# A change to a kernel

A Trainium2 kernel in Tile for eight cores. Each change is traced through the code before it is run; then its result is given, and at the end why.

## The inputs

From the reference program:

~~~python
D_MODEL = 1024
BATCH = 1
SEQ = 256
DEPTH = 2
N_MIXERS = 2
N_HEADS = 16
HEAD_DIM = D_MODEL // N_HEADS
FOX_Q_BLOCK = 128
MOBA_BLOCK = 256
MOBA_TOP_K = 3
MOBA_Q_CHUNK = 32
REL_BUCKETS = 32
REL_MAX_DIST = 128
D_FF = ((8 * D_MODEL // 3 + 255) // 256) * 256
PLE_DIM = 256
RMS_EPS = 1e-6
N_FOX = (DEPTH + 1) // 2
N_MOBA = DEPTH // 2
kernel_name = "hybrid_fox_moba_t5bias_swiglu_ple"
_drawn_inputs = setup_float32
def setup_float32(seed: int = 0) -> dict:
    key = jax.random.key(0)
    ks = jax.random.split(key, 20)
    f32 = jnp.float32
    D, H = D_MODEL, N_HEADS
    res_scale = (2.0 * DEPTH) ** -0.5
    def nrm(k, shape, scale):
        return jax.random.normal(k, shape, f32) * scale
    return {
        "x": nrm(ks[0], (BATCH, SEQ, D), 1.0),
        "p": nrm(ks[1], (DEPTH, BATCH, SEQ, PLE_DIM), 1.0),
        "attn_norm_g": 1.0 + nrm(ks[2], (DEPTH, D), 0.02),
        "fox_w_in": nrm(ks[3], (N_FOX, D, 3 * D + H), D ** -0.5),
        "fox_b_f": 2.0 + nrm(ks[4], (N_FOX, H), 0.5),
        "fox_w_o": nrm(ks[5], (N_FOX, D, D), D ** -0.5 * res_scale),
        "moba_w_in": nrm(ks[6], (N_MOBA, D, 3 * D), D ** -0.5),
        "moba_w_o": nrm(ks[7], (N_MOBA, D, D), D ** -0.5 * res_scale),
        "rel_bias_table": nrm(ks[8], (REL_BUCKETS, H), 0.5),
        "ffn_norm_g": 1.0 + nrm(ks[9], (DEPTH, D), 0.02),
        "ffn_w_in": nrm(ks[10], (DEPTH, D, 2 * D_FF), D ** -0.5),
        "ffn_w_out": nrm(ks[11], (DEPTH, D_FF, D), D_FF ** -0.5 * res_scale),
        "ple_norm_g": 1.0 + nrm(ks[12], (DEPTH, D), 0.02),
        "ple_w_gate": nrm(ks[13], (DEPTH, D, D), D ** -0.5),
        "ple_w_up": nrm(ks[14], (DEPTH, PLE_DIM, D), PLE_DIM ** -0.5 * res_scale),
        "final_norm_g": 1.0 + nrm(ks[15], (D,), 0.02),
    }
def setup_float32(seed=0):
    import zlib
    import numpy as np
    out = dict(_drawn_inputs(seed))
    spreads = {}
    factors = {'attn_norm_g': 7.763, 'ffn_norm_g': 5.152, 'ple_norm_g': 8.0, 'final_norm_g': 2.865}
    for name, (base, spread) in spreads.items():
        noise = np.random.default_rng([zlib.crc32(name.encode()), seed]).standard_normal(out[name].shape)
        drawn = base * np.exp(spread * noise) if base else spread * noise
        out[name] = __import__('jax').numpy.asarray(drawn.astype(out[name].dtype))
    for name, factor in factors.items():
        out[name] = (out[name] * factor).astype(out[name].dtype)
    return out
def setup_inputs():
    return {k: jnp.asarray(v).astype(jnp.bfloat16) for k, v in setup_float32(0).items()}
~~~

## The kernel

This version passes the check below.

~~~python
import math
import numpy as np
import ml_dtypes
import concourse.bass as bass
from concourse import mybir
BF = mybir.dt.bfloat16
F32 = mybir.dt.float32
HF = mybir.dt.float16
FSC = 2.0 ** -6
USC = 2.0 ** -4
I32 = mybir.dt.int32
ACT = mybir.ActivationFunctionType
ALU = mybir.AluOpType
AX = mybir.AxisListType
CORES = ("core_a", "core_b", "hbm")
NEG = -1.0e30
EPS = 1e-6
def input_shard_spec():
    return {
        "p": (None, None, CORES, None),
        "fox_b_f": (None, CORES),
        "rel_bias_table": (None, CORES),
        "ffn_w_out": (None, CORES, None),
        "fox_w_o": (None, CORES, None),
        "moba_w_o": (None, CORES, None),
    }
def _buckets(n):
    n = np.asarray(n)
    nf = np.maximum(n, 1).astype(np.float32)
    large = 16 + (np.log(nf / np.float32(16)) / np.float32(math.log(8.0)) * np.float32(16)).astype(np.int32)
    large = np.minimum(large, 31)
    return np.where(n < 16, n, large)
def _consts():
    p = np.arange(128)
    ident = np.eye(128)
    flip = ident[::-1]
    ones = np.full((128, 128), USC * USC / 1024.0)
    tri = (p[:, None] <= p[None, :]).astype(np.float64)
    cum = np.concatenate([tri, np.ones((128, 128))], axis=1)
    epsr = np.full((128, 32), EPS * 1024 / 128).astype(ml_dtypes.bfloat16).astype(np.float64)
    epsr[127] = EPS * 1024 - epsr[:127].sum(0)
    mask = np.concatenate([np.zeros((128, 128)), np.where(p[:, None] >= p[None, :], 0.0, NEG)], axis=1)
    sel = (p[:, None] // 4 == np.arange(32)[None, :]).astype(np.float64)
    onehot = np.zeros((128, 256))
    onehot[_buckets(255 - np.arange(256)), np.arange(256)] = 1.0
    return (np.concatenate([ident, ones, epsr], axis=1).astype(ml_dtypes.bfloat16),
            np.concatenate([cum, mask], axis=1).astype(ml_dtypes.bfloat16),
            np.concatenate([flip, onehot, sel], axis=1).astype(ml_dtypes.bfloat16))
class Cut:
    def __init__(self, n):
        self.n = (n, 8 - n)
        self.blk = (slice(0, n), slice(n, 8))
        self.col = (slice(0, n * 32), slice(n * 32, 256))
    def loc(self, k):
        return (0, k) if k < self.n[0] else (1, k - self.n[0])
    def last(self, k):
        return k in (self.n[0] - 1, 7)
U, H = Cut(3), Cut(4)
F = H
def kernel(tc, ins, outs):
    nc = tc.nc
    out = outs[0]
    pid = nc.partition_id()
    groups = [list(range(8))]
    pe, dve, act, pool_e = nc.tensor, nc.vector, nc.scalar, nc.gpsimd
    SYNC = mybir.DependencyInfo(mybir.DependencyClass.Sync, mybir.DependencyReason.DATA)
    with (
        tc.sbuf_pool(name="w", bufs=1) as wp,
        tc.sbuf_pool(name="s", bufs=1) as sp,
        tc.sbuf_pool(name="t", bufs=2) as tp_,
        tc.psum_pool(name="ps", bufs=1) as pp,
        tc.tile_pool(name="dr", bufs=1, space=bass.MemoryType.DRAM) as dp,
    ):
        cnt = [0]
        def sb(shape, dt, name, pool=sp):
            cnt[0] += 1
            return pool.tile(shape, dt, name=f"{name}_{cnt[0]}", tag=f"{name}_{cnt[0]}")
        def tmp(shape, dt, name):
            cnt[0] += 1
            return tp_.tile(shape, dt, name=f"{name}_{cnt[0]}", tag=name)
        def one(shape, dt, name):
            cnt[0] += 1
            return sp.tile(shape, dt, name=f"{name}_{cnt[0]}", tag=name)
        def ps(bank):
            cnt[0] += 1
            return pp.tile([128, 512], F32, name=f"ps_{cnt[0]}", tag=f"bank{bank}")
        uall = [None] + [[sb([128, 8, n, 32], HF, "uall") for n in U.n] for _ in range(3)]
        rall = [None] + [sb([128, 8, 32], F32, "rall") for _ in range(3)]
        oall = [[sb([128, 8, n * 32], HF, "oall") for n in U.n] for _ in range(2)]
        fall = [[sb([128, 8, n * 32], HF, "fall") for n in F.n] for _ in range(2)]
        yall = [sb([64, 8, 256], BF, "yall") for _ in range(2)]
        n_sems = 3 * 3 + 4 + 4 + 2
        c0 = sb([128, 288], BF, "c0", wp)
        c1 = sb([128, 512], BF, "c1", wp)
        c2 = sb([128, 416], BF, "c2", wp)
        t0, t1_, t2_ = _consts()
        d0 = nc.inline_tensor(t0, name="ctab0")
        d1 = nc.inline_tensor(t1_, name="ctab1")
        d2 = nc.inline_tensor(t2_, name="ctab2")
        xs = sb([32, 1024], BF, "xs", wp)
        xf = sb([128, 2, 1024], BF, "xf", wp)
        gla = sb([16, 128], BF, "gla", wp)
        glb = sb([40, 128], BF, "glb", wp)
        prow = sb([32, 2, 256], BF, "prow", wp)
        bfb = sb([128, 2], BF, "bfb", wp)
        rtab = sb([32, 2], BF, "rtab", wp)
        win = [sb([128, 8, 386], BF, "win", wp), sb([128, 8, 384], BF, "win", wp)]
        wo = [sb([128, 1024], BF, "wo", wp) for _ in range(2)]
        wf = [sb([128, 8, 704], BF, "wf", wp) for _ in range(2)]
        wfo = [sb([128, 3, 1024], BF, "wfo", wp) for _ in range(2)]
        wg = [sb([128, 8, 1024], BF, "wg", wp) for _ in range(2)]
        wu = [sb([128, 2, 1024], BF, "wu", wp) for _ in range(2)]
        ld = nc.sync
        gate_on = [None]
        def load(dst, src):
            d = ld.dma_start(out=dst, in_=src)
            if gate_on[0] is not None:
                tc.add_manual_dep(d.ins, gate_on[0].ins.name, SYNC, reason="load window")
            return d
        def w_win(l, parts):
            src = ins["fox_w_in" if l == 0 else "moba_w_in"][0].rearrange("(k p) n -> p k n", p=128)
            for s, f in parts:
                k = f * 4
                load(win[l][:, k:k + 4, s * 128:(s + 1) * 128], src[:, k:k + 4, bass.ds(pid * 128 + s * 1024, 128)])
        def w_f():
            src = ins["fox_w_in"][0].rearrange("(k p) n -> p k n", p=128)
            with nc.allow_non_contiguous_dma(reason="two gate columns"):
                load(win[0][:, :, 384:386], src[:, :, bass.ds(pid * 2 + 3072, 2)])
        def w_rows(t, src, ks):
            v = src.rearrange("(k p) n -> p k n", p=128)
            for k in ks:
                load(t[:, k, :], v[:, k, :])
        def w_wo(l):
            load(wo[l][:, :], ins["fox_w_o" if l == 0 else "moba_w_o"][0])
        def w_wf(l, parts, n=8):
            src = ins["ffn_w_in"][l].rearrange("(k p) n -> p k n", p=128)
            chunks = [(s, k) for s in parts for k in range(0, 8, 2)]
            for s, k in (chunks[:n] if n > 0 else chunks[-n:]):
                load(wf[l][:, k:k + 2, s * 352:(s + 1) * 352], src[:, k:k + 2, bass.ds(pid * 352 + s * 2816, 352)])
        def w_wfo(l, ks):
            so = ins["ffn_w_out"][l]
            for k in ks:
                if k < 2:
                    load(wfo[l][:, k, :], so[k * 128:(k + 1) * 128, :])
                else:
                    load(wfo[l][0:96, 2, :], so[256:352, :])
        def w_wg(l, ks):
            w_rows(wg[l], ins["ple_w_gate"][l], ks)
        def w_wu(l):
            w_rows(wu[l], ins["ple_w_up"][l], (0, 1))
        def vec(t):
            return t.rearrange("l (k p) -> (l k) p", p=128)
        ld.dma_start(out=xf[:, 0, :], in_=ins["x"][0][0:128, :])
        act.dma_start(out=c0[:], in_=d0[:, :])
        act.dma_start(out=gla[:], in_=vec(ins["attn_norm_g"][:, :]))
        act.dma_start(out=xf[:, 1, :], in_=ins["x"][0][128:256, :])
        w_win(0, ((0, 0), (0, 1)))
        w_f()
        ld.dma_start(out=bfb[:], in_=ins["fox_b_f"][0:1, :].to_broadcast([128, 2]))
        w_win(0, ((1, 0), (1, 1)))
        load(c1[:], d1[:, :])
        w_win(0, ((2, 0), (2, 1)))
        ld.dma_start(out=xs[:], in_=ins["x"][0][bass.ds(pid * 32, 32), :])
        load(c2[:], d2[:, :])
        w_wo(0)
        w_wf(0, (0, 1))
        w_wfo(0, range(3))
        ident = c0[:, 0:128]
        ones = c0[:, 128:256]
        epsr = c0[:, 256:288]
        cum = c1[:, 0:256]
        mask = c1[:, 256:512]
        flip = c2[:, 0:128]
        onehot = c2[0:32, 128:384]
        sel = c2[:, 384:416]
        act.preload_act_table_set("natural_log_exp_and_others")
        junk_w = sb([128, 512], BF, "junk", wp)
        pool_e.memset(junk_w[:], 0.0)
        one1 = sb([128, 64], BF, "one1")
        pool_e.memset(one1[:], 1.0)
        epsb = sb([128, 1], F32, "epsb")
        pool_e.memset(epsb[:], EPS * USC * USC)
        e0 = sb([128, 1], F32, "e0")
        pool_e.memset(e0[:], 0.0)
        pool_e.memset(e0[0:1, :], 1.0)
        brow = sb([2, 384], BF, "brow")
        pool_e.memset(brow[:, 256:384], NEG)
        pool_e.dma_start(out=glb[0:16, :], in_=vec(ins["ffn_norm_g"][:, :]))
        pool_e.dma_start(out=glb[16:32, :], in_=vec(ins["ple_norm_g"][:, :]))
        pool_e.dma_start(out=glb[32:40, :], in_=ins["final_norm_g"][:].rearrange("(k p) -> k p", p=128))
        pool_e.dma_start(out=prow[:], in_=ins["p"][:, 0].rearrange("l r c -> r l c"))
        pool_e.dma_start(out=rtab[:], in_=ins["rel_bias_table"][:, :])
        def warm(n):
            junk = ps(7)
            for _ in range(n):
                pe.matmul(junk[:], lhsT=junk_w[:, 0:128], rhs=junk_w[:], start=True, stop=True)
        ET = mybir.EngineType
        COL = (slice(0, 128), slice(128, 256))
        def row3(ap):
            return ap.rearrange("p (k r) -> p k r", r=32)
        def gcol(gi, f, tab, c):
            return tab[:, gi, c.blk[f]].unsqueeze(2).to_broadcast([128, c.n[f], 32])
        def eps_row():
            m = ps(6)
            pe.matmul(m[:, 0:32], lhsT=ones, rhs=epsr, start=True, stop=False)
            return m
        def add_squares(m, sq, ks=range(8)):
            for k in ks:
                i = pe.matmul(m[:, 0:32], lhsT=ones, rhs=sq[:, k, :], start=False, stop=(k == 7))
            return i
        last_y = [None]
        def rsqrt_terms(m, n=32):
            x = m[:, 0:n]
            y = tmp([128, n], F32, f"ny{n}")
            a = tmp([128, n], F32, f"na{n}")
            b = tmp([128, n], F32, f"nb{n}")
            dve.tensor_scalar(y[:].bitcast(I32), x.bitcast(I32), -0.5, float(0x5F111100), op0=ALU.mult, op1=ALU.add)
            dve.tensor_tensor(a[:], y[:], y[:], op=ALU.mult)
            dve.tensor_tensor(a[:], a[:], x, op=ALU.mult)
            dve.scalar_tensor_tensor(b[:], a[:], -2.25330587, a[:], op0=ALU.add, op1=ALU.mult)
            return y, b
        RQ = 2.28251924
        def rsqrt(m, n=32):
            y, b = rsqrt_terms(m, n)
            last_y[0] = dve.scalar_tensor_tensor(y[:], b[:], RQ, y[:], op0=ALU.add, op1=ALU.mult)
            return y
        with tc.manual_schedule(engines={ET.PE, ET.DVE, ET.Activation, ET.Pool}), \
                tc.collective(replica_groups=groups, sems=n_sems,
                              shared_outs=[t[:] for t in (*sum(uall[1:], []), *rall[1:], *sum(oall, []), *sum(fall, []), *yall)]) as cc:
            sem_i = [0]
            def gather(dst, src):
                s = cc.sems[sem_i[0]]
                sem_i[0] += 1
                inc = cc.remote_dma_broadcast_einops(dst, src, remote_sem=s, repeat="R p f -> S p R f")
                cc.wait_inc(s, inc, acquire=[dst])
            def alltoall(dst, src):
                s = cc.sems[sem_i[0]]
                sem_i[0] += 1
                inc = cc.remote_dma_broadcast_einops(dst, src, remote_sem=s, rearrange="R p S f -> S p R f")
                cc.wait_inc(s, inc, acquire=[dst])
            def send_u(i, f, hg):
                gather(uall[i][f][:].rearrange("p R k r -> p R (k r)"), hg[:].rearrange("p k r -> p (k r)"))
            def publish(i, srcs, gi, tab):
                for f in range(2):
                    hg = tmp([128, U.n[f], 32], HF, f"hg{U.n[f]}")
                    last = dve.tensor_tensor(hg[:], row3(srcs[f]), gcol(gi, f, tab, U), op=ALU.mult)
                    send_u(i, f, hg)
                return last
            def hilo(srcs, scale):
                hh = one([128, 256], BF, "hh")
                hl = one([128, 256], BF, "hl")
                for f in range(2):
                    act.activation(hh[:, U.col[f]], srcs[f], ACT.Copy, scale=scale)
                for f in range(2):
                    if scale == 1.0:
                        pool_e.tensor_tensor(hl[:, U.col[f]], srcs[f], hh[:, U.col[f]], op=ALU.subtract)
                    else:
                        dve.scalar_tensor_tensor(hl[:, U.col[f]], srcs[f], scale, hh[:, U.col[f]], op0=ALU.mult, op1=ALU.subtract)
                return hh, hl
            def start_sum(banks, res, c):
                o = [ps(b) for b in banks]
                for f in range(2):
                    for i in range(2):
                        pe.matmul(o[f][:, 0:c.n[f] * 32], lhsT=ident, rhs=res[i][:, c.col[f]], start=(i == 0), stop=False)
                return o
            def add_partials(o, parts, f, c):
                for R in range(8):
                    i = pe.matmul(o[f][:, 0:c.n[f] * 32], lhsT=ident, rhs=parts[f][:, R, :], start=False, stop=(R == 7))
                return i
            fs_last = [None]
            def partial_out(fs, oc, src, c, on_act):
                f, i = c.loc(oc)
                dst = fs[f][:, :, i, :]
                srcv = src[:, 0:256].rearrange("p (S r) -> p S r", S=8)
                if on_act:
                    fs_last[0] = act.copy(dst, srcv)
                else:
                    fs_last[0] = dve.tensor_copy(dst, srcv)
            def partial_tiles(name, c):
                return [sp.tile([128, 8, n, 32], HF, name=f"{name}{f}", tag=f"fs{c.n[0]}{f}") for f, n in enumerate(c.n)]
            def send_partial(dst, fs, f):
                alltoall(dst[f][:], fs[f][:].rearrange("p S k r -> p S (k r)"))
            gt = sb([128, 7, 8], F32, "gt")
            gt64 = sb([128, 7, 8], F32, "gt64")
            xb = [[ps(1), ps(2)], [ps(4), ps(5)]]
            u0 = sp.tile([128, 8, 256], HF, name="u0", tag="u0")
            ssq = [sb([128, 1], F32, "ssq") for _ in range(2)]
            junk_s = [one([128, 1024], BF, f"junk_s{t}") for t in range(2)]
            gp = ps(6)
            warm(3)
            for t in range(2):
                for k in range(8):
                    if t == 0 and k == 4:
                        pe.matmul(gp[:, 0:16], lhsT=gla[:, :], rhs=ident[0:16, 0:16], start=True, stop=True)
                    c = (k % 4) * 128
                    pe.matmul(xb[t][k // 4][:, c:c + 128], lhsT=xf[:, t, k * 128:(k + 1) * 128], rhs=ident, start=True, stop=True)
            dve.scalar_tensor_tensor(junk_s[0][:], xf[:, 0, :], 1.0, xf[:, 0, :], op0=ALU.mult, op1=ALU.mult, accum_out=ssq[0][:])
            act.mul(gt[:, 0:2].rearrange("p a k -> p (a k)"), gp[:, 0:16], USC)
            def evac_x(t, b):
                ks = slice(4 * b, 4 * b + 4)
                if (t, b) == (0, 1):
                    for k in range(4):
                        act.activation(u0[:, 4 + k, COL[t]], xb[t][1][:, k * 128:(k + 1) * 128], ACT.Copy, scale=gt[:, 0, 4 + k:5 + k])
                else:
                    dve.tensor_tensor(u0[:, ks, COL[t]], xb[t][b][:].rearrange("p (k t) -> p k t", k=4),
                                      gt[:, 0, ks].unsqueeze(2).to_broadcast([128, 4, 128]), op=ALU.mult)
            evac_x(0, 0)
            evac_x(0, 1)
            lnx = sb([128, 2], F32, "lnx")
            rcol0 = sb([128, 2], F32, "rcol0")
            act.activation(junk_s[1][:], xf[:, 1, :], ACT.Square, accum_out=ssq[1][:])
            for t in range(2):
                act.activation(lnx[:, t:t + 1], ssq[t][:], ACT.Ln, bias=epsb[:], scale=USC * USC / 1024.0)
            act.activation(rcol0[:], lnx[:], ACT.Exp, scale=-0.5)
            evac_x(1, 0)
            evac_x(1, 1)
            warm(2)
            ident32 = sb([128, 128], F32, "ident32", wp)
            pool_e.tensor_copy(ident32[:], ident)
            raf0 = sb([128, 256], F32, "raf0")
            rp0 = ps(6)
            def spread_rstd0():
                for t in range(2):
                    pe.matmul(rp0[:, t * 128:(t + 1) * 128], lhsT=rcol0[:, t:t + 1].to_broadcast([128, 128]), rhs=ident32[:], start=True, stop=True)
            pTs = [sb([128, 2, 32], BF, "pT") for _ in range(2)]
            btile = sb([128, 2, 256], BF, "btile", wp)
            res = None
            for l in range(2):
                ua = uall[2 * l]
                raf = raf0[:] if l == 0 else rall[2][:].rearrange("p R r -> p (R r)")
                qp, kp, vp = ps(1), ps(2), ps(3)
                lg = [[ps(0), ps(6)], [ps(4), ps(5)]]
                if l == 1:
                    uc = [sp.tile([128, U.n[f], 256], HF, name=f"uc_{f}", tag=f"uc{f}") for f in range(2)]
                    for f in range(2):
                        dve.tensor_copy(uc[f][:].rearrange("p k (R r) -> p R k r", R=8), ua[f][:])
                def piece(k):
                    f, i = U.loc(k)
                    return ua[f][:, :, i, :]
                def mov(k):
                    return u0[:, k, :] if l == 0 else piece(k)
                def stat(k, t):
                    c = slice(t * 128, (t + 1) * 128)
                    return u0[:, k, c] if l == 0 else uc[U.loc(k)[0]][:, U.loc(k)[1], c]
                def proj(o, s, f):
                    for k in range(8)[(U if l else H).blk[f]]:
                        i = pe.matmul(o[:, 0:256], lhsT=win[l][:, k, s * 128:(s + 1) * 128], rhs=mov(k), start=(k == 0), stop=(k == 7))
                    return i
                def vproj(f):
                    for t in range(2):
                        for k in range(8)[(U if l else H).blk[f]]:
                            pe.matmul(vp[:, t * 256:t * 256 + 128], lhsT=stat(k, t), rhs=win[l][:, k, 256:384],
                                      start=(k == 0 and t == 0), stop=(k == 7 and t == 1))
                def split(o, j, sc):
                    full = one([128, 256], F32, f"qf{j}")
                    dve.scalar_tensor_tensor(full[:], o[:, 0:256], sc, raf, op0=ALU.mult, op1=ALU.mult)
                    hi16 = one([128, 256], HF, f"qh{j}")
                    act.copy(hi16[:], full[:])
                    return full, hi16, one([128, 256], HF, f"ql{j}")
                def split_k(o):
                    hi16 = one([128, 256], HF, "qh1")
                    dve.tensor_tensor(hi16[:], o[:, 0:256], raf, op=ALU.mult)
                    full = one([128, 256], F32, "qf1")
                    dve.tensor_tensor(full[:], o[:, 0:256], raf, op=ALU.mult)
                    lo16 = one([128, 256], HF, "ql1")
                    dve.tensor_tensor(lo16[:], full[:], hi16[:], op=ALU.subtract)
                    return full, hi16, lo16
                def split_lo(t):
                    pool_e.tensor_tensor(t[2][:], t[0][:], t[1][:], op=ALU.subtract)
                CS = (slice(0, 128), slice(0, 256))
                def first_terms():
                    for qt in (1, 0):
                        for hh in range(2):
                            if l == 1:
                                pe.matmul(lg[qt][hh][:, CS[qt]], lhsT=flip, rhs=btile[:, hh, (1 - qt) * 128:256], start=True, stop=False)
                            else:
                                pe.matmul(lg[qt][hh][:, CS[qt]], lhsT=ident, rhs=mask[:, (1 - qt) * 128:256], start=True, stop=False)
                if l == 0:
                    rcol = rcol0
                else:
                    rcol = sb([128, 2], F32, "rcol")
                def rcols():
                    rc = ps(7)
                    for t in range(2):
                        pe.matmul(rc[:, t:t + 1], lhsT=raf[:, t * 128:(t + 1) * 128], rhs=e0[:], start=True, stop=True)
                    return rc
                vn = one([128, 2, 128], HF, "vn")
                def vscale():
                    dve.tensor_tensor(vn[:], vp[:].rearrange("p (t c) -> p t c", t=2)[:, :, 0:128],
                                      rcol[:].unsqueeze(2).to_broadcast([128, 2, 128]), op=ALU.mult)
                def logits(qt, a, b, stop):
                    for hh in range(2):
                        r = slice(hh * 64, hh * 64 + 64)
                        pe.matmul(lg[qt][hh][:, CS[qt]], lhsT=a[r, qt * 128:(qt + 1) * 128], rhs=b[r, CS[qt]], start=False, stop=stop)
                if l == 0:
                    proj(qp, 0, 0)
                    proj(qp, 0, 1)
                    fp = ps(3)
                    for t in range(2):
                        for k in range(8):
                            pe.matmul(fp[:, t * 2:t * 2 + 2], lhsT=stat(k, t), rhs=win[0][:, k, 384:386],
                                      start=(k == 0 and t == 0), stop=(k == 7 and t == 1))
                    spread_rstd0()
                    proj(kp, 1, 0)
                    proj(kp, 1, 1)
                    fl = sb([128, 2, 2], F32, "f")
                    for t in range(2):
                        dve.scalar_tensor_tensor(fl[:, t, :], fp[:, t * 2:t * 2 + 2], rcol[:, t:t + 1], bfb[:], op0=ALU.mult, op1=ALU.add)
                    ab = sb([128, 2, 2], F32, "ab")
                    dve.scalar_tensor_tensor(ab[:], fl[:], -1.0, fl[:], op0=ALU.mult, op1=ALU.max)
                    ng = sb([128, 2, 2], F32, "ng")
                    dve.tensor_scalar(ng[:], fl[:], -1.0, 0.0, op0=ALU.mult, op1=ALU.max)
                    e = sb([128, 2, 2], F32, "e")
                    act.copy(raf0[:], rp0[:, 0:256])
                    act.activation(e[:], ab[:], ACT.Exp, scale=-1.0)
                    ln = sb([128, 2, 2], F32, "ln")
                    act.activation(ln[:], e[:], ACT.Ln, bias=1.0)
                    q3 = split(qp, 0, 0.125)
                    sfp = sb([128, 2, 2], F32, "sfp")
                    pool_e.tensor_tensor(sfp[:], ln[:], ng[:], op=ALU.add)
                    hi = sb([128, 2, 2], BF, "hi")
                    pool_e.tensor_copy(hi[:], sfp[:])
                    lo = sb([128, 2, 2], BF, "lo")
                    pool_e.tensor_tensor(lo[:], sfp[:], hi[:], op=ALU.subtract)
                    split_lo(q3)
                    k3 = split_k(kp)
                    first_terms()
                    (_, qh, ql), (_, kh, kl) = q3, k3
                    for v in (hi, lo):
                        for qt in (1, 0):
                            for hh in range(2):
                                for t in range(qt + 1):
                                    dst = slice(t * 128, CS[qt].stop)
                                    pe.matmul(lg[qt][hh][:, dst], lhsT=v[:, t, hh:hh + 1].to_broadcast([128, 128]),
                                              rhs=cum[:, 0:dst.stop - dst.start], start=False, stop=False)
                    for qt in (1, 0):
                        logits(qt, qh, kh, False)
                    for qt in (1, 0):
                        logits(qt, ql, kh, False)
                        logits(qt, qh, kl, True)
                    vproj(0)
                    vproj(1)
                else:
                    proj(qp, 0, 0)
                    proj(kp, 1, 0)
                    proj(qp, 0, 1)
                    q3 = split(qp, 0, 0.125)
                    proj(kp, 1, 1)
                    split_lo(q3)
                    k3 = split_k(kp)
                    rc = rcols()
                    first_terms()
                    (_, qh, ql), (_, kh, kl) = q3, k3
                    for qt in (1, 0):
                        logits(qt, qh, kh, False)
                    vproj(0)
                    for qt in (1, 0):
                        logits(qt, ql, kh, False)
                        logits(qt, qh, kl, True)
                    vproj(1)
                mx = sb([128, 4], F32, "mx")
                P = [[one([128, 128 + 128 * qt], HF, f"P{qt}{i}") for i in range(2)] for qt in range(2)]
                T = [[one([128, 128 + 128 * qt], HF, f"T{qt}{i}") for i in range(2)] for qt in range(2)]
                pT_ = [[ps(4), ps(5)], [ps(1), ps(2)]]
                def rowmax(qt, hh):
                    i = qt * 2 + hh
                    dve.tensor_reduce(mx[:, i:i + 1], lg[qt][hh][:, CS[qt]], axis=AX.X, op=ALU.max, negate=True)
                def expo(qt, hh):
                    i = qt * 2 + hh
                    act.activation(P[qt][hh][:], lg[qt][hh][:, CS[qt]], ACT.Exp, bias=mx[:, i:i + 1])
                def flip_p(qt, hh):
                    for t in range(qt + 1):
                        pe.matmul(pT_[qt][hh][:, t * 128:(t + 1) * 128], lhsT=P[qt][hh][:, t * 128:(t + 1) * 128], rhs=ident, start=True, stop=True)
                def evac(eng, qt, hh):
                    if eng is act:
                        act.copy(T[qt][hh][:], pT_[qt][hh][:, CS[qt]])
                    else:
                        dve.tensor_copy(T[qt][hh][:], pT_[qt][hh][:, CS[qt]])
                op = [ps(1), ps(3)]
                rb = [ps(2), ps(0)]
                def headmm(o, qt, w):
                    for hh in range(2):
                        for t in range(qt + 1):
                            pe.matmul(o[qt][hh * 64:hh * 64 + 64, 0:128], lhsT=one1[:] if w is None else w[:, t, hh * 64:hh * 64 + 64],
                                      rhs=T[qt][hh][:, t * 128:(t + 1) * 128], start=(t == 0), stop=(t == qt))
                def pv():
                    for o, w in ((rb, None), (op, vn)):
                        for qt in (1, 0):
                            headmm(o, qt, w)
                oT = one([128, 256], HF, "oT")
                lsum = [one([128, 128], F32, f"lsum{t}") for t in range(2)]
                rinv = [one([128, 128], F32, f"rinv{t}") for t in range(2)]
                def finish_o():
                    for qt in (1, 0):
                        act.activation(lsum[qt][:], rb[qt][:, 0:128], ACT.Ln)
                    for qt in (1, 0):
                        act.activation(rinv[qt][:], lsum[qt][:], ACT.Exp, scale=-1.0)
                        dve.tensor_tensor(oT[:, COL[qt]], op[qt][:, 0:128], rinv[qt][:], op=ALU.mult)
                if l == 1:
                    dve.tensor_copy(rcol[:], rc[:, 0:2])
                for qt in (1, 0):
                    for hh in range(2):
                        rowmax(qt, hh)
                        expo(qt, hh)
                vscale()
                flip_p(1, 0)
                flip_p(1, 1)
                flip_p(0, 0)
                flip_p(0, 1)
                evac(dve, 1, 0)
                evac(act, 1, 1)
                evac(dve, 0, 0)
                evac(act, 0, 1)
                pv()
                finish_o()
                if l == 0:
                    xp = ps(6)
                    pe.matmul(xp[:, 256:296], lhsT=glb[:, :], rhs=ident[0:40, 0:40], start=True, stop=True)
                    for i in range(4):
                        pe.matmul(xp[:, 296 + i * 32:328 + i * 32], lhsT=prow[:, i // 2, (i % 2) * 128:(i % 2) * 128 + 128],
                                  rhs=ident[0:32, 0:32], start=True, stop=True)
                    for k in range(8):
                        pe.matmul(xp[:, k * 32:(k + 1) * 32], lhsT=xs[:, k * 128:(k + 1) * 128], rhs=ident[0:32, 0:32], start=True, stop=True)
                    hrow = one([128, 256], F32, "hrow")
                    act.copy(hrow[:], xp[:, 0:256])
                    for i in range(2):
                        act.copy(pTs[i][:].rearrange("p b r -> p (b r)"), xp[:, 296 + i * 64:360 + i * 64])
                    act.mul(gt[:, 2:7].rearrange("p a k -> p (a k)"), xp[:, 256:296], USC)
                    pool_e.tensor_scalar(gt64[:], gt[:], 1.0 / FSC, None, op0=ALU.mult)
                    res = (one([128, 256], BF, "hh"), one([128, 256], BF, "hl"))
                    pool_e.tensor_copy(res[0][:], hrow[:])
                    pool_e.tensor_tensor(res[1][:], hrow[:], res[0][:], op=ALU.subtract)
                    warm(2)
                else:
                    warm(3)
                fs = partial_tiles(f"os_{l}", U)
                for oc in range(8):
                    o = ps((0, 3, 4, 5, 6, 7, 1, 2)[oc])
                    pe.matmul(o[:, 0:256], lhsT=wo[l][:, oc * 128:(oc + 1) * 128], rhs=oT[:], start=True, stop=True)
                    partial_out(fs, oc, o, U, oc in (0, 2, 4, 6, 7))
                    if U.last(oc):
                        send_partial(oall[l], fs, U.loc(oc)[0])
                gate_on[0] = fs_last[0]
                if l == 0:
                    w_rows(wu[0], ins["ple_w_up"][0], (0,))
                m = eps_row()
                so = start_sum((0, 3), res, U)
                soh = [so[f][:, 0:U.n[f] * 32] for f in range(2)]
                sq = one([128, 8, 32], BF, "sq")
                if l == 0:
                    bp = ps(4)
                    pe.matmul(bp[0:2, 0:256], lhsT=rtab[:, :], rhs=onehot, start=True, stop=True)
                    act.copy(brow[:, 0:256], bp[0:2, 0:256])
                warm(3)
                for f in range(2):
                    add_partials(so, oall[l], f, U)
                publish(2 * l + 1, soh, 2 + l, gt)
                for f in range(2):
                    act.activation(sq[:, U.blk[f], :], row3(soh[f]), ACT.Square)
                gate_on[0] = add_squares(m, sq)
                w_rows(wu[l], ins["ple_w_up"][l], (1,) if l == 0 else (0,))
                y = rsqrt(m)
                gather(rall[2 * l + 1][:], y[:])
                gate_on[0] = last_y[0]
                if l == 0:
                    w_wg(0, range(8))
                    bdr = dp.tile([2, 384], BF, name="bdr")
                    load(bdr[:, :], brow[:])
                    base = bdr[:, :]
                else:
                    w_rows(wu[1], ins["ple_w_up"][1], (1,))
                    w_wg(1, range(8))
                res = hilo(soh, FSC)
                ua = uall[2 * l + 1]
                raf = rall[2 * l + 1][:].rearrange("p R r -> p (R r)")
                gb = [ps(1), ps(2), ps(4)]
                ub = [ps(5), ps(6), ps(3)]
                def ffn_in(o, s, m, ks):
                    M = 128 if m < 2 else 96
                    c = s * 352 + m * 128
                    for k in ks:
                        i = pe.matmul(o[0:M, 0:256], lhsT=wf[l][:, k, c:c + M], rhs=piece(k), start=(k == 0), stop=(k == 7))
                    return i
                aT = one([128, 3, 256], HF, "aT")
                g1 = [tmp([128, 256], F32, "g1") for _ in range(3)]
                gr = [one([128, 256], F32, f"gr{m}") for m in range(3)]
                def gate_a(m):
                    M = 128 if m < 2 else 96
                    dve.tensor_tensor(g1[m][0:M, :], gb[m][0:M, 0:256], raf[0:M, :], op=ALU.mult)
                def gate_b(m):
                    M = 128 if m < 2 else 96
                    th = tmp([128, 256], F32, "th")
                    act.activation(th[0:M, :], g1[m][0:M, :], ACT.Tanh, scale=0.5)
                    g2 = tmp([128, 256], F32, "g2")
                    pool_e.tensor_tensor(g2[0:M, :], g1[m][0:M, :], raf[0:M, :], op=ALU.mult)
                    dve.scalar_tensor_tensor(gr[m][0:M, :], th[0:M, :], 1.0, g2[0:M, :], op0=ALU.add, op1=ALU.mult)
                def up_half(m):
                    M = 128 if m < 2 else 96
                    dve.scalar_tensor_tensor(aT[0:M, m, :], gr[m][0:M, :], 0.5 * FSC, ub[m][0:M, 0:256], op0=ALU.mult, op1=ALU.mult)
                first, rest = range(U.n[0]), range(U.n[0], 8)
                for m in range(3):
                    ffn_in(gb[m], 0, m, first)
                ffn_in(ub[0], 1, 0, first)
                for m in range(3):
                    ffn_in(gb[m], 0, m, rest)
                ffn_in(ub[0], 1, 0, rest)
                for m in (1, 2):
                    ffn_in(ub[m], 1, m, range(8))
                gate_a(0)
                gate_a(1)
                gate_b(0)
                gate_a(2)
                gate_b(1)
                up_half(0)
                gate_b(2)
                up_half(1)
                up_half(2)
                fs = partial_tiles(f"fs_{l}", F)
                fps = [ps((1, 2, 4, 5, 6, 3)[oc % 6]) for oc in range(8)]
                def ffn_out(oc, ms):
                    for m in ms:
                        K = 128 if m < 2 else 96
                        pe.matmul(fps[oc][:, 0:256], lhsT=wfo[l][0:K, m, oc * 128:(oc + 1) * 128], rhs=aT[0:K, m, :], start=(m == 0), stop=(m == 2))
                    if 2 in ms:
                        partial_out(fs, oc, fps[oc], F, oc % 2 == 1)
                for oc in range(3):
                    ffn_out(oc, (0, 1))
                for oc in range(3):
                    ffn_out(oc, (2,))
                for oc in range(3, 8):
                    ffn_out(oc, (0, 1, 2))
                    if F.last(oc):
                        send_partial(fall[l], fs, F.loc(oc)[0])
                gate_on[0] = fs_last[0]
                if l == 0:
                    w_win(1, ((0, 0), (1, 0), (0, 1), (1, 1), (2, 0), (2, 1)))
                    load(btile[:], bass.AP(tensor=base.tensor, offset=base.offset, ap=[[1, 128], [384, 2], [1, 256]]))
                upp = ps(3)
                for oc in range(8):
                    for k in range(2):
                        pe.matmul(upp[:, oc * 32:(oc + 1) * 32], lhsT=wu[l][:, k, oc * 128:(oc + 1) * 128], rhs=pTs[l][:, k, :],
                                  start=(k == 0), stop=(k == 1))
                nx = 1 if l == 0 else 6
                HT = HF if l else F32
                up = one([128, 8, 32], HT, f"up{l}")
                act.mul(up[:], row3(upp[:, 0:256]), 0.5)
                upg = one([128, 8, 32], F32, "upg")
                if l == 0:
                    pool_e.tensor_tensor(upg[:], up[:], gt[:, nx, :].unsqueeze(2).to_broadcast([128, 8, 32]), op=ALU.mult)
                spp = start_sum((0, 4), res, F)
                sp3 = [row3(spp[f][:, 0:F.n[f] * 32]) for f in range(2)]
                m = eps_row()
                gz = ps(1)
                sq = one([128, 8, 32], BF, "sq")
                hgp = [tmp([128, n, 32], HF, f"hg{n}") for n in F.n]
                h2u = one([128, 8, 32], HT, f"h2u{l}")
                h2g = one([128, 8, 32], F32, "h2g")
                h2s = one([128, F.n[1], 32], F32, "h2s")
                def gate_mm(f, ocs):
                    for oc in ocs:
                        for k in range(8)[F.blk[f]]:
                            pe.matmul(gz[:, oc * 32:(oc + 1) * 32], lhsT=wg[l][:, k, oc * 128:(oc + 1) * 128], rhs=hgp[f][:, F.loc(k)[1], :],
                                      start=(k == 0 and oc == 0), stop=(k == 7 and oc == 7))
                add_partials(spp, fall[l], 0, F)
                dve.tensor_tensor(hgp[0][:], sp3[0], gcol(4 + l, 0, gt64, F), op=ALU.mult)
                act.activation(sq[:, F.blk[0], :], sp3[0], ACT.Square, scale=1.0 / FSC)
                dve.scalar_tensor_tensor(h2u[:, F.blk[0], :], sp3[0], 1.0 / FSC, up[:, F.blk[0], :], op0=ALU.mult, op1=ALU.add)
                if l == 0:
                    pool_e.tensor_tensor(h2g[:, F.blk[0], :], h2u[:, F.blk[0], :], gcol(nx, 0, gt, F), op=ALU.mult)
                gate_mm(0, range(0, 3))
                add_partials(spp, fall[l], 1, F)
                act.activation(sq[:, F.blk[1], :], sp3[1], ACT.Square, scale=1.0 / FSC)
                dve.tensor_tensor(hgp[1][:], sp3[1], gcol(4 + l, 1, gt64, F), op=ALU.mult)
                act.activation(h2s[:], sp3[1], ACT.Copy, scale=1.0 / FSC)
                pool_e.tensor_tensor(h2u[:, F.blk[1], :], h2s[:], up[:, F.blk[1], :], op=ALU.add)
                if l == 0:
                    pool_e.tensor_tensor(h2g[:, F.blk[1], :], h2u[:, F.blk[1], :], gcol(nx, 1, gt, F), op=ALU.mult)
                gate_mm(0, range(3, 8))
                add_squares(m, sq)
                gate_mm(1, range(8))
                C = H if l else U
                def chain(name, dt=F32):
                    return [one([128, 5, 32], dt, f"{name}{f}" + ("h" if dt == HF else ""))[:, 0:C.n[f], :] for f in range(2)]
                zr = chain("zr")
                th = chain("th", HT)
                t1 = chain("t1")
                t2 = chain("t2", HT)
                h3 = one([128, 8, 32], F32, "h3")
                zy = chain("zy")
                def rows(t, f):
                    return t[:].unsqueeze(1).to_broadcast([128, C.n[f], 32])
                gz3 = row3(gz[:, 0:256])
                y, b = rsqrt_terms(m)
                if l == 0:
                    m = eps_row()
                warm(9 if l == 0 else 6)
                for f in range(2):
                    dve.tensor_tensor(zy[f][:], gz3[:, C.blk[f], :], rows(y, f), op=ALU.mult)
                for f in range(2):
                    dve.scalar_tensor_tensor(zr[f][:], rows(b, f), RQ, zy[f][:], op0=ALU.add, op1=ALU.mult)
                    act.activation(th[f][:], zr[f][:], ACT.Tanh, scale=0.5)
                act.preload_act_table_set("natural_log_exp_and_others")
                sq = one([128, 8, 32], BF, "sq")
                if l == 0:
                    for f in range(2):
                        pool_e.tensor_tensor(t2[f][:], th[f][:], up[:, C.blk[f], :], op=ALU.mult)
                    hg = [tmp([128, n, 32], HF, f"hg{n}") for n in U.n]
                    def next_h(f):
                        dve.tensor_tensor(h3[:, C.blk[f], :], t2[f][:], h2u[:, C.blk[f], :], op=ALU.add)
                        act.activation(sq[:, C.blk[f], :], h3[:, C.blk[f], :], ACT.Square)
                    dve.tensor_tensor(t1[0][:], th[0][:], upg[:, U.blk[0], :], op=ALU.mult)
                    dve.tensor_tensor(hg[0][:], t1[0][:], h2g[:, U.blk[0], :], op=ALU.add)
                    send_u(2, 0, hg[0])
                    dve.tensor_tensor(t1[1][:], th[1][:], upg[:, U.blk[1], :], op=ALU.mult)
                    next_h(0)
                    gate_on[0] = dve.tensor_tensor(hg[1][:], t1[1][:], h2g[:, U.blk[1], :], op=ALU.add)
                    send_u(2, 1, hg[1])
                    next_h(1)
                    add_squares(m, sq)
                    y = sb([128, 32], F32, "y1")
                    lny = sb([128, 32], F32, "lny")
                    act.activation(lny[:], m[:, 0:32], ACT.Ln)
                    gate_on[0] = act.activation(y[:], lny[:], ACT.Exp, scale=-0.5)
                    w_wo(1)
                    w_wf(1, (0, 1))
                    w_wfo(1, range(3))
                    gather(rall[2][:], y[:])
                    res = hilo([h3[:, C.blk[f], :].rearrange("p k r -> p (k r)") for f in range(2)], 1.0)
                else:
                    h3f = chain("h3f", HF)
                    sqf = [one([128, 4, 32], BF, f"sqf{f}") for f in range(2)]
                    hgf = one([128, 2, 32, 4], HF, "hgf")
                    for f in range(2):
                        dve.tensor_tensor(t2[f][:], th[f][:], up[:, C.blk[f], :], op=ALU.mult)
                    for f in range(2):
                        dve.tensor_tensor(h3f[f][:], t2[f][:], h2u[:, C.blk[f], :], op=ALU.add)
                        pool_e.tensor_tensor(hgf[:, :, :, 2 * f:2 * f + 2].rearrange("p b r j -> p j b r"), h3f[f][:].rearrange("p (j b) r -> p j b r", b=2),
                                             gt[:, nx, C.blk[f]].rearrange("p (j b) -> p j b", b=2).unsqueeze(3).to_broadcast([128, 2, 2, 32]), op=ALU.mult)
                    for f in range(2):
                        dve.tensor_tensor(sqf[f][:], h3f[f][:], h3f[f][:], op=ALU.mult)
            m = eps_row()
            for k in range(8):
                pe.matmul(m[:, 0:32], lhsT=ones, rhs=sqf[k // 4][:, k % 4, :], start=False, stop=(k == 7))
            msel = sb([128, 32], F32, "msel")
            mc = sb([128, 1], F32, "mc")
            dve.scalar_tensor_tensor(msel[:], m[:, 0:32], 1.0, sel, op0=ALU.mult, op1=ALU.mult, accum_out=mc[:])
            yp = ps(3)
            for b in range(2):
                pe.matmul(yp[:, b * 128:(b + 1) * 128], lhsT=hgf[:, b].rearrange("p r j -> p (r j)"), rhs=ident, start=True, stop=True)
            lnv = sb([128, 1], F32, "lnv")
            yc = sb([128, 1], F32, "yc")
            act.activation(lnv[:], mc[:], ACT.Ln)
            act.activation(yc[:], lnv[:], ACT.Exp, scale=-0.5)
            ys = sb([128, 256], BF, "ys")
            act.activation(ys[:], yp[:, 0:256], ACT.Copy, scale=yc[:])
            for f in range(2):
                gather(yall[f][:], ys[f * 64:f * 64 + 64, :])
            ov = out[0].rearrange("(R r) (j c) -> (r j) R c", r=32, j=4)
            for f in range(2):
                (nc.sync, nc.scalar)[f].dma_start(out=ov[f * 64:f * 64 + 64], in_=yall[f][:])
~~~

## The check

Each version is built for the chip and then run in the instruction-level simulator with its race detector on. The run must end, and the outputs must be finite and agree with the reference within bounds. A version can fail by a data race, a semaphore race, a deadlock, NaN or inf, wrong values, a read of memory that it has not written, or a refusal by the build. The simulator fills memory that was never written with NaN and refuses most reads of bytes that still belong to an earlier tile. Tile gives a tile its slot at its first write; tiles of one tag take their slots in the order in which the code first writes them, while other ready work may be reordered; a deadlock over slots is found when the kernel is built.

## Change 1, to the kernel above

~~~diff
--- before.py
+++ after.py
@@ -284,7 +284,6 @@
             gt64 = sb([128, 7, 8], F32, "gt64")
             xb = [[ps(1), ps(2)], [ps(4), ps(5)]]
             u0 = sp.tile([128, 8, 256], HF, name="u0", tag="u0")
-            ssq = [sb([128, 1], F32, "ssq") for _ in range(2)]
             junk_s = [one([128, 1024], BF, f"junk_s{t}") for t in range(2)]
             gp = ps(6)
             warm(3)
@@ -294,27 +293,25 @@
                         pe.matmul(gp[:, 0:16], lhsT=gla[:, :], rhs=ident[0:16, 0:16], start=True, stop=True)
                     c = (k % 4) * 128
                     pe.matmul(xb[t][k // 4][:, c:c + 128], lhsT=xf[:, t, k * 128:(k + 1) * 128], rhs=ident, start=True, stop=True)
-            dve.scalar_tensor_tensor(junk_s[0][:], xf[:, 0, :], 1.0, xf[:, 0, :], op0=ALU.mult, op1=ALU.mult, accum_out=ssq[0][:])
-            act.mul(gt[:, 0:2].rearrange("p a k -> p (a k)"), gp[:, 0:16], USC)
-            def evac_x(t, b):
-                ks = slice(4 * b, 4 * b + 4)
-                if (t, b) == (0, 1):
-                    for k in range(4):
-                        act.activation(u0[:, 4 + k, COL[t]], xb[t][1][:, k * 128:(k + 1) * 128], ACT.Copy, scale=gt[:, 0, 4 + k:5 + k])
-                else:
-                    dve.tensor_tensor(u0[:, ks, COL[t]], xb[t][b][:].rearrange("p (k t) -> p k t", k=4),
-                                      gt[:, 0, ks].unsqueeze(2).to_broadcast([128, 4, 128]), op=ALU.mult)
+            ssq2 = sb([128, 2], F32, "ssq2")
+            act.activation(junk_s[0][:], xf[:, 0, :], ACT.Square, accum_out=ssq2[:, 0:1])
+            dve.tensor_scalar(gt[:, 0:2].rearrange("p a k -> p (a k)"), gp[:, 0:16], USC, None, op0=ALU.mult)
+            def evac_x(t, b, n=4):
+                ks = slice(4 * b, 4 * b + n)
+                dve.tensor_tensor(u0[:, ks, COL[t]], xb[t][b][:, 0:n * 128].rearrange("p (k t) -> p k t", k=n),
+                                  gt[:, 0, ks].unsqueeze(2).to_broadcast([128, n, 128]), op=ALU.mult)
             evac_x(0, 0)
+            evac_x(1, 0)
             evac_x(0, 1)
+            evac_x(1, 1, 2)
             lnx = sb([128, 2], F32, "lnx")
             rcol0 = sb([128, 2], F32, "rcol0")
-            act.activation(junk_s[1][:], xf[:, 1, :], ACT.Square, accum_out=ssq[1][:])
-            for t in range(2):
-                act.activation(lnx[:, t:t + 1], ssq[t][:], ACT.Ln, bias=epsb[:], scale=USC * USC / 1024.0)
+            act.activation(junk_s[1][:], xf[:, 1, :], ACT.Square, accum_out=ssq2[:, 1:2])
+            act.activation(lnx[:], ssq2[:], ACT.Ln, bias=epsb[:], scale=USC * USC / 1024.0)
             act.activation(rcol0[:], lnx[:], ACT.Exp, scale=-0.5)
-            evac_x(1, 0)
-            evac_x(1, 1)
-            warm(2)
+            for k in (6, 7):
+                act.activation(u0[:, k, COL[1]], xb[1][1][:, (k - 4) * 128:(k - 3) * 128], ACT.Copy, scale=gt[:, 0, k:k + 1])
+            warm(1)
             ident32 = sb([128, 128], F32, "ident32", wp)
             pool_e.tensor_copy(ident32[:], ident)
             raf0 = sb([128, 256], F32, "raf0")
@@ -393,14 +390,15 @@
                         r = slice(hh * 64, hh * 64 + 64)
                         pe.matmul(lg[qt][hh][:, CS[qt]], lhsT=a[r, qt * 128:(qt + 1) * 128], rhs=b[r, CS[qt]], start=False, stop=stop)
                 if l == 0:
-                    proj(qp, 0, 0)
-                    proj(qp, 0, 1)
+                    for k in range(8):
+                        if k == 4:
+                            spread_rstd0()
+                        pe.matmul(qp[:, 0:256], lhsT=win[0][:, k, 0:128], rhs=mov(k), start=(k == 0), stop=(k == 7))
                     fp = ps(3)
                     for t in range(2):
                         for k in range(8):
                             pe.matmul(fp[:, t * 2:t * 2 + 2], lhsT=stat(k, t), rhs=win[0][:, k, 384:386],
                                       start=(k == 0 and t == 0), stop=(k == 7 and t == 1))
-                    spread_rstd0()
                     proj(kp, 1, 0)
                     proj(kp, 1, 1)
                     fl = sb([128, 2, 2], F32, "f")
@@ -467,7 +465,7 @@
                     dve.tensor_reduce(mx[:, i:i + 1], lg[qt][hh][:, CS[qt]], axis=AX.X, op=ALU.max, negate=True)
                 def expo(qt, hh):
                     i = qt * 2 + hh
-                    act.activation(P[qt][hh][:], lg[qt][hh][:, CS[qt]], ACT.Exp, bias=mx[:, i:i + 1])
+                    act.activation(P[qt][hh][:], lg[qt][hh][:, CS[qt]], ACT.Exp, bias=mx[:, i:i + 1], accum_out=lsum[:, i:i + 1])
                 def flip_p(qt, hh):
                     for t in range(qt + 1):
                         pe.matmul(pT_[qt][hh][:, t * 128:(t + 1) * 128], lhsT=P[qt][hh][:, t * 128:(t + 1) * 128], rhs=ident, start=True, stop=True)
@@ -477,42 +475,43 @@
                     else:
                         dve.tensor_copy(T[qt][hh][:], pT_[qt][hh][:, CS[qt]])
                 op = [ps(1), ps(3)]
-                rb = [ps(2), ps(0)]
-                def headmm(o, qt, w):
+                lsum = sb([128, 4], F32, "lsum")
+                rinv = sb([128, 4], HF, "rinv")
+                rs = ps(7)
+                def spread_rinv(qt):
+                    for hh in range(2):
+                        i = qt * 2 + hh
+                        pe.matmul(rs[hh * 64:hh * 64 + 64, COL[qt]], lhsT=rinv[:, i:i + 1].to_broadcast([128, 64]), rhs=ident, start=True, stop=True)
+                def inverse(qt):
+                    with nc.allow_low_precision(reason="the output is rounded to 16 bits next"):
+                        dve.reciprocal(rinv[:, qt * 2:qt * 2 + 2], lsum[:, qt * 2:qt * 2 + 2])
+                def pv(qt):
                     for hh in range(2):
                         for t in range(qt + 1):
-                            pe.matmul(o[qt][hh * 64:hh * 64 + 64, 0:128], lhsT=one1[:] if w is None else w[:, t, hh * 64:hh * 64 + 64],
+                            pe.matmul(op[qt][hh * 64:hh * 64 + 64, 0:128], lhsT=vn[:, t, hh * 64:hh * 64 + 64],
                                       rhs=T[qt][hh][:, t * 128:(t + 1) * 128], start=(t == 0), stop=(t == qt))
-                def pv():
-                    for o, w in ((rb, None), (op, vn)):
-                        for qt in (1, 0):
-                            headmm(o, qt, w)
                 oT = one([128, 256], HF, "oT")
-                lsum = [one([128, 128], F32, f"lsum{t}") for t in range(2)]
-                rinv = [one([128, 128], F32, f"rinv{t}") for t in range(2)]
-                def finish_o():
-                    for qt in (1, 0):
-                        act.activation(lsum[qt][:], rb[qt][:, 0:128], ACT.Ln)
-                    for qt in (1, 0):
-                        act.activation(rinv[qt][:], lsum[qt][:], ACT.Exp, scale=-1.0)
-                        dve.tensor_tensor(oT[:, COL[qt]], op[qt][:, 0:128], rinv[qt][:], op=ALU.mult)
-                if l == 1:
-                    dve.tensor_copy(rcol[:], rc[:, 0:2])
+                def finish_o(qt):
+                    dve.tensor_tensor(oT[:, COL[qt]], op[qt][:, 0:128], rs[:, COL[qt]], op=ALU.mult)
                 for qt in (1, 0):
                     for hh in range(2):
                         rowmax(qt, hh)
                         expo(qt, hh)
                 vscale()
-                flip_p(1, 0)
-                flip_p(1, 1)
-                flip_p(0, 0)
-                flip_p(0, 1)
+                for qt, hh in ((1, 0), (1, 1), (0, 0), (0, 1)):
+                    flip_p(qt, hh)
                 evac(dve, 1, 0)
-                evac(act, 1, 1)
-                evac(dve, 0, 0)
+                inverse(1)
+                evac(dve, 1, 1)
+                spread_rinv(1)
+                pv(1)
+                evac(act, 0, 0)
+                inverse(0)
                 evac(act, 0, 1)
-                pv()
-                finish_o()
+                spread_rinv(0)
+                pv(0)
+                finish_o(1)
+                finish_o(0)
                 if l == 0:
                     xp = ps(6)
                     pe.matmul(xp[:, 256:296], lhsT=glb[:, :], rhs=ident[0:40, 0:40], start=True, stop=True)
~~~

### Trace

1. Hunks in order.
- `ssq` pair dropped. `ssq2` [128,2] F32 takes both accumulators.
- Prologue: the t=0 square moves to ACT and the `gt[:, 0:2]` scaling to DVE. `evac_x` runs on DVE with a width `n`, and k=6,7 of t=1 go to ACT after the Exp. `warm(2)` becomes `warm(1)` (bank 7).
- Layer 0 projection: `proj(qp,0,·)` becomes an explicit k loop with `spread_rstd0()` (bank 6) at k=4.
- `expo` gains `accum_out=lsum[:, i:i + 1]`.
- Attention tail: `rb` (banks 2, 0) goes. `lsum` [128,4] F32, `rinv` [128,4] HF and `rs = ps(7)` arrive. `pv`, `inverse`, `spread_rinv` and `finish_o` run per qt. The lines `if l == 1:` / `dve.tensor_copy(rcol[:], rc[:, 0:2])` are removed.

2. Prologue sums. ACT writes `ssq2[:, 0:1]` for t=0 and `ssq2[:, 1:2]` for t=1, then `act.activation(lnx[:], ssq2[:], ACT.Ln, ...)` reads both columns. Both writers precede it in the code and are tracked writes of one tile. `bias=epsb[:]` is [128,1] and has its memset above. Both columns are defined.

3. Does every part of `u0` still get written? `evac_x(0,0)` covers k 0–3 of columns 0–127, and `evac_x(1,0)` covers k 0–3 of 128–255. `evac_x(0,1)` covers k 4–7 of 0–127, and `evac_x(1,1,2)` covers k 4–5 of 128–255. The ACT loop with k=6 reads `xb[1][1][:, 256:384]` and with k=7 reads 384:512. That makes all 8×256.
With n=2 the PSUM slice is 0:256, rearranged to [128,2,128], matching `gt[:, 0, 4:6]` broadcast to [128,2,128]. DVE and ACT both read bank 5 here; Tile's tracking orders two engines in one bank of one tensor.

4. Could `spread_rstd0()` at k=4 wait on something behind it? It needs `rcol0` (ACT Exp) and `ident32` (Pool copy). Exp depends on the two squares, not on PE. `rp0 = ps(6)` follows `gp = ps(6)`, whose last reader is the DVE scaling of `gt`. At k=6 PE needs `u0[:, 6, ...]`, which ACT writes after Exp, again without PE. `qp` accumulates in bank 1 while `rp0` writes bank 6, so the interleaved `start=True` clears only another bank's bits. No cycle exists.

5. Row sums. For qt=1, `expo` writes lsum columns 2 and 3; for qt=0, columns 0 and 1. `lsum` is a Python name bound before the first call of `expo`. `inverse(1)` reads 2:4 and `inverse(0)` reads 0:2, each after its writers. The row maximum contributes exp(0), so each sum is at least about 1 and at most about 256; its reciprocal fits fp16. These sums are fp32 before P is rounded, a small difference from the old ones-matmul.

6. `spread_rinv(1)`: for hh=0, `rinv[:, 2:3]` broadcast to [128,64] is the stationary operand and `ident` the moving one. Output row m, column n is therefore rinv[n], on partitions 0–63, columns 128:256 of bank 7. hh=1 fills partitions 64–127. qt=0 fills columns 0:128. Its `start=True` clears bits, not data, and nothing accumulates, so the qt=1 values survive. An fp16 operand against bf16 `ident` already appears in `flip_p`. The values land where `finish_o` looks.

7. Banks of the tail. `pT_[1]` holds banks 1 and 2; `pT_[0]` holds 4 and 5. `op[1]` in bank 3 follows `vp`, released by `vscale()`. `op[0]` in bank 1 follows `evac(dve, 1, 0)`, both earlier in DVE's order than anything waiting on `pv(0)`. `rs` in bank 7 is released after `finish_o(0)`; the next bank 7 user, `warm(2)` or `warm(3)`, comes later on PE than `pv(0)`. In layer 1, `rc = ps(7)` is first written by `rcols()` before `rs`, and now has no reader, so its release depends on PE alone. No slot deadlock appears.

8. `finish_o` has a new operand pair: `dve.tensor_tensor(oT[:, COL[qt]], op[qt][:, 0:128], rs[:, COL[qt]], op=ALU.mult)`. Is that legal? `op[qt]` is a PSUM tile and `rs = ps(7)` is a PSUM tile. The Trainium skill's PSUM page states that a VectorE instruction may take at most one tensor input from PSUM, and that a second is read as zeros with no error. On the chip `oT` would be zero and the attention output lost. The old code kept `rinv` in SBUF for this. The rule is described as a silent one, so a refusal by the builder does not follow from it; it is possible.

9. The removed copy. For layer 0, `rcol = rcol0`, written by the Exp in step 2. For layer 1, `rcol = sb([128, 2], F32, "rcol")`, a fresh tag with a fresh slot. Who writes it now? `rc = rcols()` writes only PSUM bank 7. The sole line that moved it, `dve.tensor_copy(rcol[:], rc[:, 0:2])`, is deleted, and no added line names `rcol` as an output. `if l == 0: ... fl` reads `rcol` only in layer 0.

10. First read in layer 1: `vscale()` runs `dve.tensor_tensor(vn[:], vp..., rcol[:].unsqueeze(2).to_broadcast([128, 2, 128]), op=ALU.mult)`. All 128×2 values are unwritten on every schedule. A tile gets its slot at its first write, and this tile has none. If the bytes are reached anyway and no check stops the read, the simulator's fill is NaN, which would pass into `vn`, `op`, `oT` and every partial sum sent from `oall[1]`.

11. Remaining places. `one1` loses its readers, which is harmless. `evac(act, 0, 0)` reads bank 4 on ACT after `flip_p(0, 0)`, a tracked dependency. The collective semaphore count is untouched.

12. Weighing. Two faults stand. The layer 1 read of `rcol` with no writer is certain from the printed lines and is of the kind the check names directly. The double PSUM input in `finish_o` occurs earlier, in layer 0; if the builder checks it, the failure would be a refusal. As the rule is described as raising no error, the forecast is a read of never-written memory at `vscale()` in layer 1, with a build refusal over the two PSUM operands as the next likeliest.

Verdict before the run: it reads memory that it has not written, or goes out of bounds (chance of passing: 2 in 100).

### Result

The version was refused by the build.

~~~text
AssertionError: tensor_tensor: in0 and in1 cannot both be in PSUM; an instruction reads at most one non-scalar input from PSUM (copy one to SBUF first)
~~~

## Trying a fix

Step 8 names it: the message's in0 is `op[qt][:, 0:128]` and in1 is `rs[:, COL[qt]]` in `finish_o`, both PSUM. `rs` goes through SBUF first. Steps 9 and 10 found the unwritten layer 1 `rcol`; its copy returns before the row maxima.

~~~diff
--- before.py
+++ after.py
@@ -492,6 +492,10 @@
                                       rhs=T[qt][hh][:, t * 128:(t + 1) * 128], start=(t == 0), stop=(t == qt))
                 oT = one([128, 256], HF, "oT")
+                rsb = one([128, 256], F32, "rsb")
                 def finish_o(qt):
-                    dve.tensor_tensor(oT[:, COL[qt]], op[qt][:, 0:128], rs[:, COL[qt]], op=ALU.mult)
+                    act.copy(rsb[:, COL[qt]], rs[:, COL[qt]])
+                    dve.tensor_tensor(oT[:, COL[qt]], op[qt][:, 0:128], rsb[:, COL[qt]], op=ALU.mult)
+                if l == 1:
+                    dve.tensor_copy(rcol[:], rc[:, 0:2])
                 for qt in (1, 0):
                     for hh in range(2):
~~~

Each product now has one PSUM input, and `rcol` is written before `vscale()` in both layers. `rsb` takes 1 KiB per partition, while the change dropped four [128, 128] F32 tiles, 2 KiB. The copy out of `rc` precedes `rs` on bank 7, and PE waits for it without a cycle. The remaining risk is numerical: reciprocals rounded to fp16 and row sums taken before `P` is rounded. Both errors are small, so a pass is likely. Chance of passing: 88 in 100.

The patched version passed the check.

The pass confirms the cure of the refused product: `oT` now takes one PSUM input. It does not show that the restored `rcol` copy was needed, since no run tested that line alone, and the patched version was not run on a chip. The rest of the change is kept.

## Why change 1 failed

The rule is that a VectorE instruction takes at most one tensor input from PSUM. The message gives it, and so does the PSUM page of the Trainium skill. It is checked as the instruction is built, first at `finish_o(1)` in layer 0. In the passing kernel `rinv[qt]` was an SBUF tile, which kept the product within the rule.

On a chip. The build refuses this version, so no program exists and nothing reaches a chip.

The trace in hindsight. Step 8 found the cause, quoted the right line and left a refusal open as possible. Step 12 took silence on the chip as silence in the builder; nothing printed supported that, and the check's list of failures includes a refusal by the build. It then ranked the layer 1 read above a fault fixed by the operands' memory spaces, which exist at build time and in layer 0, before layer 1 is even traced.

Steps 9 and 10 are right that `rcol` has no writer in layer 1, and the patched version restores that line. How that fault would show alone was not run. Step 10 has one direction wrong: `send_partial(oall[l], fs, ...)` sends the partial sums from `fs` into `oall[1]`, not from `oall[1]`. Step 4's "again without PE" is also too strong, since the ACT copies for k=6 and 7 read `xb[1][1]`, which PE wrote; those matmuls come earlier on PE, so its finding of no cycle stands.

To carry over. When a change leaves a VectorE instruction with a tensor input in PSUM, whether the operand moved or the instruction is new, check where its other tensor input lives. A pointer scalar does not count. Here the two PSUM inputs of a `tensor_tensor` were refused while the kernel was built, ahead of any fault that needs a run.
